# A change to a kernel

A Trainium2 kernel in Tile for eight cores. Each change is traced through the code before it is run; then its result is given, and at the end why.

## The inputs

From the reference program:

~~~python
D_MODEL = 1024
BATCH = 1
SEQ = 2048
DEPTH = 1
CTX_LEN = 256
GRID_W = 64
ATT_HEADS = 8
ATT_KV_HEADS = 2
ATT_GROUP = ATT_HEADS // ATT_KV_HEADS
ATT_HEAD_DIM = 64
ATT_WIDTH = ATT_HEADS * ATT_HEAD_DIM
ATT_KV_WIDTH = ATT_KV_HEADS * ATT_HEAD_DIM
AXIS_DIM = ATT_HEAD_DIM // 2
ROPE_THETA = 10000.0
Q_BLOCK = 128
HG_HEADS = 4
HG_HEAD_DIM = 128
HG_WIDTH = HG_HEADS * HG_HEAD_DIM
MIX_WIDTH = ATT_WIDTH + HG_WIDTH
CHUNK = 64
D_FF = ((8 * D_MODEL // 3 + 255) // 256) * 256
EPS = 1e-6
IN_SIZES = (ATT_WIDTH, ATT_KV_WIDTH, ATT_KV_WIDTH, HG_WIDTH, HG_WIDTH, HG_WIDTH, HG_WIDTH, HG_WIDTH)
IN_COLS = sum(IN_SIZES)
IN_SPLIT_IDX = tuple(int(v) for v in np.cumsum(IN_SIZES)[:-1])
kernel_name = "hymba_gqa_hgrn2_prefix_dit_block"
_drawn_inputs = setup_float32
def setup_float32(seed: int = 0) -> dict:
    key = jax.random.key(0)
    ks = jax.random.split(key, 17)
    nrm = lambda k, shape, s: jax.random.normal(k, shape, jnp.float32) * s
    return {
        "x": nrm(ks[0], (BATCH, SEQ, D_MODEL), 1.0),
        "c": nrm(ks[1], (BATCH, D_MODEL), 1.0),
        "ctx": nrm(ks[2], (BATCH, CTX_LEN, D_MODEL), 1.0),
        "c_ctx": nrm(ks[3], (D_MODEL,), 1.0),
        "w_mod": nrm(ks[4], (DEPTH, D_MODEL, 6 * D_MODEL), 0.5 * D_MODEL ** -0.5),
        "b_mod": nrm(ks[5], (DEPTH, 6 * D_MODEL), 0.02),
        "g_norm1": 1.0 + nrm(ks[6], (DEPTH, D_MODEL), 0.02),
        "w_in": nrm(ks[7], (DEPTH, D_MODEL, IN_COLS), D_MODEL ** -0.5),
        "g_q": 1.0 + nrm(ks[8], (DEPTH, ATT_HEAD_DIM), 0.02),
        "g_k": 1.0 + nrm(ks[9], (DEPTH, ATT_HEAD_DIM), 0.02),
        "lb_raw": nrm(ks[10], (DEPTH + 1, 2, HG_WIDTH), 0.5),
        "g_hg": 1.0 + nrm(ks[11], (DEPTH, HG_HEAD_DIM), 0.02),
        "w_out": nrm(ks[12], (DEPTH, MIX_WIDTH, D_MODEL), MIX_WIDTH ** -0.5),
        "g_norm2": 1.0 + nrm(ks[13], (DEPTH, D_MODEL), 0.02),
        "w_gu": nrm(ks[14], (DEPTH, D_MODEL, 2 * D_FF), D_MODEL ** -0.5),
        "w_down": nrm(ks[15], (DEPTH, D_FF, D_MODEL), D_FF ** -0.5),
        "g_final": 1.0 + nrm(ks[16], (D_MODEL,), 0.02),
    }
def setup_float32(seed=0):
    import zlib
    import numpy as np
    out = dict(_drawn_inputs(seed))
    spreads = {}
    factors = {'ctx': 8.0,
     'c_ctx': 7.014,
     'g_norm1': 8.0,
     'g_q': 8.0,
     'g_k': 8.0,
     'lb_raw': 8.0,
     'g_hg': 8.0,
     'g_norm2': 8.0,
     'g_final': 2.861}
    for name, (base, spread) in spreads.items():
        noise = np.random.default_rng([zlib.crc32(name.encode()), seed]).standard_normal(out[name].shape)
        drawn = base * np.exp(spread * noise) if base else spread * noise
        out[name] = __import__('jax').numpy.asarray(drawn.astype(out[name].dtype))
    for name, factor in factors.items():
        out[name] = (out[name] * factor).astype(out[name].dtype)
    return out
def setup_inputs():
    return {k: jnp.asarray(v).astype(jnp.bfloat16) for k, v in setup_float32(0).items()}
~~~

## The kernel

This version passes the check below. Parts that the changes do not touch are left out, as marked.

~~~python
import ml_dtypes
import numpy as np
import concourse.bass as bass
from concourse import mybir
from concourse.libnrt import CoreAddress, get_dma_mask_from_physical, logical_to_physical_core_id
F32 = mybir.dt.float32
BF = mybir.dt.bfloat16
U8 = mybir.dt.uint8
I32 = mybir.dt.int32
ALU = mybir.AluOpType
ACT = mybir.ActivationFunctionType
AX = mybir.AxisListType
# ... lines 13 to 29 left out
def _masks():
    s = np.arange(128)
    out = np.zeros((128, 7, 2, 64), np.uint8)
    for li in range(7):
        m = 1 << li
# ... lines 35 to 37 left out
        out[:, li, 0] = same(s, second) & (((s // m) % 2) == 0)[:, None]
        out[:, li, 1] = same(s, first) & (((s // m) % 2) == 1)[:, None]
    return out
def kernel(tc, ins, outs):
    nc = tc.nc
    out = outs[0]
    V, S, G, PE, SY = nc.vector, nc.scalar, nc.gpsimd, nc.tensor, nc.sync
# ... lines 45 to 50 left out
    ins = {k: v[tuple(slice(None) for _ in v.shape)] for k, v in ins.items()}
# ... lines 52 to 60 left out
    with es:
# ... lines 62 to 64 left out
        def psum_split(nbig, nsmall):
            if psum:
                psum.pop("cm").close()
            st = ExitStack()
            kw = dict(reuse_waits="tile") if psum else {}
            psum["cm"] = st
            n = "%d%d" % (nbig, nsmall)
            psum["b"] = st.enter_context(tc.psum_pool(name="psb" + n, bufs=nbig, **kw))
# ... lines 73 to 79 stand in the diff
            return pool.tile(shape, dt, name=name, tag=share.get(name, name))
        def big(shape=(128, 1024), dt=F32):
            return psum["b"].tile(list(shape), dt, name="big", tag="big")
        def small(shape=(128, 512), dt=F32):
            return psum["s"].tile(list(shape), dt, name="sm", tag="sm")
        def rsq(dst, src, n, tag, pool):
            xe = pool.tile([128, n], F32, name=tag + "xe", tag=tag + "xe")
            y = pool.tile([128, n], F32, name=tag + "y", tag=tag + "y")
            t = pool.tile([128, n], F32, name=tag + "t", tag=tag + "t")
            V.tensor_scalar(xe[:], src, EPS, None, op0=ALU.add)
            V.tensor_scalar(t[:].bitcast(I32), xe[:].bitcast(I32), 1, None, op0=ALU.logical_shift_right)
            V.tensor_scalar(y[:].bitcast(I32), t[:].bitcast(I32), -1.0, float(0x5F3759DF), op0=ALU.mult, op1=ALU.add)
            for it in range(2):
                V.tensor_tensor(t[:], y[:], y[:], op=ALU.mult)
                V.scalar_tensor_tensor(t[:], t[:], 0.5, xe[:], op0=ALU.mult, op1=ALU.mult)
                V.scalar_tensor_tensor(y[:] if it < 1 else dst, t[:], 1.5, y[:], op0=ALU.subtract, op1=ALU.mult)
        def dep(a, b, sync=False):
            kind = mybir.DependencyClass.Sync if sync else mybir.DependencyClass.NoSync
            tc.add_manual_dep(a.ins, b.ins.name, mybir.DependencyInfo(kind, mybir.DependencyReason.DATA), reason="order")
        def wchunk():
            return wp.tile([128, 4096], BF, name="w", tag="w")
        pp = es.enter_context(tc.sbuf_pool(name="pp", bufs=4))
        pa_cm = tc.sbuf_pool(name="pa", bufs=1)
        pa = pa_cm.__enter__()
# ... lines 104 to 106 left out
        ident = T([128, 128], BF, "identb")
        identb = ident
        S.dma_start(out=ident[:], in_=ident_d[:, :])
        wm = T([128, 8, 768], BF, "wm", pa)
        wmv = wmod_d.rearrange("(k p) c -> p k c", p=128)
        for i in range(4):
            SY.dma_start(out=wm[:, 2 * i:2 * i + 2, :], in_=wmv[:, 2 * i:2 * i + 2, :])
        xt = T([128, 2, 1024], BF, "xt")
        S.dma_start(out=xt[:], in_=x_d.rearrange("(t p) d -> p t d", p=128))
        pr = T([64, 128], BF, "pr", pa)
        G.dma_start(out=pr[0:6, :], in_=ins["b_mod"].rearrange("o (r p) -> (o r) p", p=128))
        G.dma_start(out=pr[6:14, :], in_=ins["g_norm1"].rearrange("o (r p) -> (o r) p", p=128))
        G.dma_start(out=pr[14:22, :], in_=ins["g_norm2"].rearrange("o (r p) -> (o r) p", p=128))
        G.dma_start(out=pr[22:38, :], in_=ins["lb_raw"].rearrange("l d (h p) -> (l d h) p", p=128))
        G.dma_start(out=pr[38:39, :], in_=ins["g_hg"])
        ct = T([128, 2, 1024], BF, "ct", pa)
        SY.dma_start(out=ct[:], in_=ctx_d.rearrange("(t p) d -> p t d", p=128))
# ... lines 124 to 129 left out
        G.dma_start(out=gqk[:, 0, :], in_=ins["g_q"].partition_broadcast(128))
        G.dma_start(out=gqk[:, 1, :], in_=ins["g_k"].partition_broadcast(128))
# ... lines 132 to 134 left out
        masks = T([128, 7, 2, 64], U8, "masks", pa)
# ... lines 136 to 138 left out
        def load(dst, src):
            d = SY.dma_start(out=dst, in_=src)
            if len(stream) >= 2:
                dep(d, stream[-2], True)
            elif gate_on[0] is not None:
                dep(d, gate_on[0], True)
            stream.append(d)
        def load_halves(dst, src, n):
            for a in range(0, n, n // 2):
                load(dst[:, a:a + n // 2], src[:, a:a + n // 2])
        wts = {}
        def load_in():
# ... lines 151 to 154 left out
            wts["q"] = win_chunk(0)
            wts["ff"] = win_chunk(1792)
            wts["fb"] = win_chunk(2304)
            wts["hq"] = win_chunk(768)
            load(masks[:], mask_d[:, :, :, :])
# ... lines 160 to 163 left out
            wts["ctx"] = wctx
            wts["hi"] = win_chunk(1280)
            wts["g"] = win_chunk(2816)
            load(gfin[:], ins["g_final"].rearrange("(o d) -> o d", o=1).partition_broadcast(128))
        def load_out():
            wo = [wchunk() for _ in range(2)]
            for hf in range(2):
                load(wo[0][64 * hf:64 * hf + 64, :].rearrange("p (j c) -> p j c", j=4),
                     wout_d[256 * hf:256 * hf + 256, :].rearrange("(j p) c -> p j c", p=64))
            load(wo[1][:].rearrange("p (j c) -> p j c", j=4),
                 wout_d[512:1024, :].rearrange("(j p) c -> p j c", p=128))
            wts["o"] = [w[:].rearrange("p (j c) -> p j c", j=4) for w in wo]
# ... lines 176 to 187 left out
        S.preload_act_table_set("silu_and_others")
# ... lines 189 to 199 left out
        for _ in range(22):
# ... lines 201 to 222 left out
        b2 = T([128, 9], F32, "b2", pa)
# ... lines 224 to 226 left out
        a2 = T([128, 9], F32, "a2", pa)
# ... lines 228 to 279 left out
        order = ExitStack()
        order.enter_context(tc.manual_schedule(engines={mybir.EngineType.PE}))
# ... lines 282 to 286 left out
        for t_ in (KM, KC):
# ... lines 288 to 291 left out
        for t_ in (VM, VC):
            G.memset(t_[:, :, 64:128], 1.0)
        def rope(dst, src, nh, qk, tt, rstd, tag):
            t1 = T([128, nh, 64], F32, tag + "t1", pa)
            t2 = T([128, nh, 2, 2, 16], F32, tag + "t2", pa)
# ... lines 297 to 309 left out
        def keys(nm):
# ... lines 311 to 315 left out
            kv = T([128, 2, 256], F32, "kv" + nm, pa)
            S.activation(kv[:], pk[:, :, 0:256], ACT.Copy)
            rk = T([128, 2, 2], F32, "rk" + nm, pa)
            sq = T([128, 2, 2, 64], F32, "ksq", pa)
# ... lines 320 to 336 left out
            def finish():
                pt = small((128, 256), BF)
                for tt in range(2):
                    PE.transpose(pt[:, tt * 128:(tt + 1) * 128], kr[:, tt, :], identb[:])
# ... lines 341 to 344 left out
        wq_v = wts["q"][:].rearrange("p (k c) -> p k c", k=8)
        QA = [[T([128, 4, 128], BF, "QA%d%d" % (g, tt)) for tt in range(2)] for g in range(2)]
        for tt in range(2):
            G.memset(QA[1][tt][0:64, :, :], 0.0)
            G.memset(QA[0][tt][64:128, :, :], 0.0)
        def queries(tt, pq, qsb):
            rq = T([128, 8], F32, "rq%d" % tt, pa)
            sq = T([128, 8, 64], F32, "qsq", pa)
            S.activation(sq[:], qsb[:, tt, :].rearrange("p (n d) -> p n d", n=8), ACT.Square, scale=0.125)
            V.tensor_reduce(rq[:], sq[:], axis=AX.X, op=ALU.add)
            rsq(rq[:], rq[:], 8, "q", pa)
            qp = T([128, 4, 2, 64], BF, "qp%d" % tt, pa)
            rope(qp[:].rearrange("p j g d -> p g j d"), qsb[:, tt, :], 8, 0, tt, rq[:], "q")
            def finish():
                pt = small((128, 4, 128), BF)
                for j in range(4):
                    PE.transpose(pt[:, j, :], qp[:, j].rearrange("p g d -> p (g d)"), identb[:])
                S.activation(QA[0][tt][0:64, :, :], pt[0:64, :, :], ACT.Copy)
                S.activation(QA[1][tt][64:128, :, :], pt[64:128, :, :], ACT.Copy)
            return finish
        qsb = T([128, 2, 512], F32, "qsb", pa)
        def q_proj(tt):
            pq = small((128, 512))
            for k in range(8):
                PE.matmul(pq[:], lhsT=hT["x"][:, k, tt * 128:(tt + 1) * 128], rhs=wq_v[:, k, :],
                          start=(k == 0), stop=(k == 7))
            S.activation(qsb[:, tt, :], pq[:], ACT.Copy)
            return queries(tt, pq, qsb)
        tanhs = []
        def chan_proj(w, done):
            wv = wts[w][:].rearrange("p (k c) -> p k c", k=8)
            for hp in range(2):
                p = small((128, 2, 256))
                for h in range(2):
                    c = (2 * hp + h) * 128
                    for k in range(8):
                        PE.matmul(p[:, h, :], lhsT=wv[:, k, c:c + 128], rhs=hT["x"][:, k, :],
                                  start=(k == 0), stop=(k == 7))
                        yield
                done(hp, p)
        FG = T([128, 8, 256], F32, "FG", pa)
        Kd = T([128, 8, 256], BF, "Kd", pa)
        def decay_proj(d):
            tf = T([128, 4, 256], F32, "tf", pa)
            def done(hp, p):
                tanhs.append(S.activation(tf[:, 2 * hp:2 * hp + 2, :], p[:], ACT.Tanh, scale=0.5))
                for h in (2 * hp, 2 * hp + 1):
                    u = d * 4 + h
                    S.activation(FG[:, u, :], tf[:, h, :], ACT.Identity, scale=b2[:, u:u + 1], bias=a2[:, u:u + 1])
                    G.tensor_scalar(Kd[:, u, :], tf[:, h, :], nb2[:, u:u + 1], b2[:, u:u + 1], op0=ALU.mult, op1=ALU.add)
            yield from chan_proj("ff" if d == 0 else "fb", done)
        sgt = T([128, 4, 256], BF, "sgt")
        Sc = T([128, 128], F32, "Sc", pa)
        gates = [T([128, 1024], BF, "gate%d" % gi) for gi in range(2)]
        ghg = T([128, 1], F32, "ghg")
        icx = T([128, 2, 128], BF, "icx", pa)
        tcx = T([128, 256], F32, "tcx", pa)
        Q0 = T([128, 4, 256], BF, "Q0", pa)
        VI = T([128, 2, 512], BF, "VI", pa)
        def ctx_proj():
            pf = small((128, 256))
            wctx = wts["ctx"]
            for k in range(8):
                PE.matmul(pf[:], lhsT=wctx[:, k, 0:128], rhs=hT["c"][:, k, :], start=(k == 0), stop=(k == 7))
                yield
            tanhs.append(S.activation(tcx[:], pf[:], ACT.Tanh, scale=0.5))
            pi = small((128, 2, 128))
            for tt in range(2):
                for k in range(8):
                    PE.matmul(pi[:, tt, :], lhsT=hT["c"][:, k, tt * 128:(tt + 1) * 128], rhs=wctx[:, k, 128:256],
                              start=(k == 0), stop=(k == 7))
                    yield
            S.activation(icx[:], pi[:], ACT.Copy)
        def gate_silu(dst, w):
            def done(hp, p):
                tanhs.append(S.activation(dst[:, 2 * hp:2 * hp + 2, :], p[:], ACT.Silu))
            yield from chan_proj(w, done)
        def val_proj():
            whi_v = wts["hi"][:].rearrange("p (k c) -> p k c", k=8)
            for tt in range(2):
                p = small((128, 512))
                for k in range(8):
                    PE.matmul(p[:], lhsT=hT["x"][:, k, tt * 128:(tt + 1) * 128], rhs=whi_v[:, k, :],
                              start=(k == 0), stop=(k == 7))
                    yield
                    yield
                S.activation(VI[:, tt, :], p[:], ACT.Copy)
        def gate_rows():
# ... lines 433 to 435 left out
            for gi in range(2):
                for hf in range(2):
                    p = small((128, 4, 128))
                    for k in range(4):
                        c = gi * 8 + hf * 4 + k
                        PE.matmul(p[:, k, :], lhsT=gcol[:, c:c + 1].to_broadcast([128, 128]), rhs=identb[:],
                                  start=True, stop=True)
                    S.activation(gates[gi][:, hf * 512:hf * 512 + 512], p[:].rearrange("p k c -> p (k c)"), ACT.Copy)
# ... lines 444 to 453 stand in the diff
            m = 1
            while m <= 128:
                n = 256 // (2 * m)
                tv = Tc[:].rearrange("p (n two) -> p n two", two=2)
                kv4 = kcx[:].rearrange("p d (n two m) -> p d n two m", two=2, m=m)
                G.tensor_tensor(kv4[:, 0, :, 0, :], kv4[:, 0, :, 0, :], tv[:, :, 1:2].to_broadcast([128, n, m]), op=ALU.mult)
                G.tensor_tensor(kv4[:, 1, :, 1, :], kv4[:, 1, :, 1, :], tv[:, :, 0:1].to_broadcast([128, n, m]), op=ALU.mult)
                if m < 128:
                    Tn = T([128, n], F32, "Tc%d" % m, pa)
                    G.tensor_tensor(Tn[:], tv[:, :, 0], tv[:, :, 1], op=ALU.mult)
                    Tc = Tn
# ... lines 465 to 477 stand in the diff
            S.activation(Sc[:], psc[:], ACT.Copy)
            yield
        c0 = 128.0 ** -0.5
        OS = T([128, 4, 256], F32, "OS")
        QS = T([128, 8, 256], BF, "QS")
        SR = T([128, 8, 128], BF, "SR")
# ... lines 484 to 561 stand in the diff
                for si in range(2):
                    PE.matmul(p[:, u, :], lhsT=KT[:, si, u, :], rhs=VI[:, si, h * 128:(h + 1) * 128],
# ... lines 564 to 571 stand in the diff
            yield
# ... lines 573 to 584 stand in the diff
            for d in range(2):
                V.tensor_copy(chain[d][:, 7 * d, :], Sc[:])
            for i in range(7):
                for a, b, d in ((i, i + 1, 0), (7 - i, 6 - i, 1)):
                    V.scalar_tensor_tensor(chain[d][:, b, :], chain[d][:, a, :], Dr[:, a:a + 1],
                                           RS[:, a, 0:128], op0=ALU.mult, op1=ALU.add)
            SI = T([128, 8, 128], BF, "SI", pa)
            V.tensor_scalar(chain[0][:], chain[0][:], flag[:, 0:1], None, op0=ALU.mult)
            lastg[0] = V.scalar_tensor_tensor(SI[:], chain[1][:], flag[:, 1:2], chain[0][:], op0=ALU.mult, op1=ALU.add)
            with tc.collective(replica_groups=GROUPS, shared_outs=[SR[:]], sems=1) as cc:
                inc = cc.remote_dma_broadcast_einops(SR[:], SI[:], remote_sem=cc.sems[0], rearrange="R P S F -> S P R F")
                cc.wait_inc(cc.sems[0], inc, acquire=[SR[:]])
            yield
        def keyK(kt, g, rows):
            if kt < 16:
                r, tt = kt // 2, kt % 2
                return KG[rows, r, g * 256 + tt * 128: g * 256 + tt * 128 + 128]
            return KC[rows, g, (kt - 16) * 128:(kt - 15) * 128]
        def keyV(kt, g):
            if kt < 16:
                r, tt = kt // 2, kt % 2
                return VG[:, r, tt * 192 + g * 64: tt * 192 + g * 64 + 128]
            return VC[:, kt - 16, g * 64: g * 64 + 128]
        attT = [T([128, 4, 128], BF, "attT%d" % tt) for tt in range(2)]
        half = (slice(0, 64), slice(64, 128))
        NZ = [T([128, 4, 128], BF, "NZ%d" % tt) for tt in range(2)]
        for tt in range(2):
            G.memset(NZ[tt][:], 0.0)
        mxs = {}
        def pass1_chunk(tt, j, c):
            p = big((128, 2, 512))
            for g in range(2):
                lq = QA[g][tt][half[g], j, :]
                if c < 4:
                    rk_ = KG[half[g], 2 * c:2 * c + 2, g * 256:(g + 1) * 256]
                    PE.matmul(p[:, g, :].rearrange("p (r t) -> p r t", r=2), lhsT=lq, rhs=rk_, start=True, stop=True)
                else:
                    PE.matmul(p[:, g, 0:256], lhsT=lq, rhs=KC[half[g], g, :], start=True, stop=True)
            V.tensor_reduce(mxs[tt, j][:, :, c:c + 1], p[:] if c < 4 else p[:, :, 0:256], axis=AX.X, op=ALU.max)
        def pass1_main(tt):
            for j in range(4):
                mxs[tt, j] = pp.tile([128, 2, 5], F32, name="mx", tag="mx")
                for c in range(4):
                    pass1_chunk(tt, j, c)
                    yield
        def pass1_end(tt):
            for j in range(4):
                pass1_chunk(tt, j, 4)
                for g in range(2):
                    col = 64 * (1 - g)
                    last = V.tensor_reduce(NZ[tt][:, j, col:col + 1], mxs[tt, j][:, g, :], axis=AX.X, op=ALU.max, negate=True)
                yield
            ps = small((128, 4, 128), BF)
            for j in range(4):
                dep(PE.transpose(ps[:, j, :], NZ[tt][:, j, :], identb[:]), last)
            S.activation(QA[0][tt][64:65, :, :], ps[64:65], ACT.Copy)
# ... lines 641 to 677 stand in the diff
            while gens:
                for g_ in list(gens):
                    try:
                        next(g_)
                    except StopIteration:
                        gens.remove(g_)
        def seq(*gens):
            for g_ in gens:
                yield from g_
        def every(n, g_):
            for _ in g_:
                for _ in range(n):
                    yield
        def step(g_, n):
            for _ in range(n):
                if next(g_, False) is False:
                    return
        q_finish = [q_proj(0), q_proj(1)]
        d0 = decay_proj(0)
        step(d0, 24)
# ... lines 698 to 705 left out
            cc.wait_inc(cc.sems[0], i1, acquire=[KG[:]])
            cc.wait_inc(cc.sems[1], i2, acquire=[VG[:]])
        step(d0, 100)
        trans1("c", 1)
        q_finish[0]()
        kc_finish = keys("c")
        run(decay_proj(1))
# ... lines 713 to 752 stand in the diff
                PE.matmul(p[:, i, :], lhsT=onesb[:], rhs=o2[:, i * 512:(i + 1) * 512], start=True, stop=True)
            rso = T([128, 1024], F32, "rso", pb)
            dep(S.activation(rso[:], p[:].rearrange("p i c -> p (i c)"), ACT.Ln, bias=epst[:]), pre[0])
            S.activation(rso[:], rso[:], ACT.Exp, scale=-0.5)
            V.tensor_tensor(rso[:], rso[:], OSf, op=ALU.mult)
            V.scalar_tensor_tensor(hgT[:].rearrange("p h t -> p (h t)"), rso[:], ghg[:],
                                   sgt[:].rearrange("p h t -> p (h t)"), op0=ALU.mult, op1=ALU.mult)
            yield
        x1 = T([128, 2, 1024], F32, "x1", pb)
        h2 = [T([128, 8, 128], BF, "h2%d" % tt, pb) for tt in range(2)]
        ms2 = T([128, 4], F32, "ms2", pb)
        wo_v = wts["o"]
        def post(tt):
            p = big((128, 2, 512))
# ... lines 767 to 776 stand in the diff
            S.activation(jk[:], x1[:, tt, :], ACT.Square, scale=1.0 / 32, accum_out=ms2[:, tt:tt + 1])
            rsq(ms2[:, tt:tt + 1], ms2[:, tt:tt + 1], 1, "n2", pb)
            xs2 = T([128, 1024], BF, "xs2%d" % tt, pb)
            V.tensor_scalar(xs2[:], x1[:, tt, :], ms2[:, tt:tt + 1], None, op0=ALU.mult)
            yield
            for kq in range(2):
                ps = small((128, 4, 128), BF)
                for k4 in range(4):
                    k = kq * 4 + k4
                    PE.transpose(ps[:, k4, :], xs2[:, k * 128:(k + 1) * 128], identb[:])
                for k4 in range(4):
                    k = kq * 4 + k4
                    if k4 % 2 == 0:
                        V.tensor_scalar(h2[tt][:, k, :], ps[:, k4, :], A2[:, k:k + 1], modv[:, 24 + k, 0:1],
                                        op0=ALU.mult, op1=ALU.add)
                    else:
                        S.activation(h2[tt][:, k, :], ps[:, k4, :], ACT.Identity,
                                     scale=A2[:, k:k + 1], bias=modv[:, 24 + k, 0:1])
            yield
# ... lines 796 to 802 stand in the diff
            p = big((128, 2, 2, 256))
            for f in range(2):
                for s in range(2):
                    for tt in tts:
                        for k in range(8):
                            PE.matmul(p[:, f, s, tt * 128:tt * 128 + 128], lhsT=wgu[i][:, k, s, f * 128:(f + 1) * 128],
                                      rhs=h2[tt][:, k, :], start=(k == 0), stop=(k == 7))
            ts_ = slice(tts[0] * 128, tts[-1] * 128 + 128)
# ... lines 811 to 821 stand in the diff
            gu(i, [0, 1])
        for i in range(6):
# ... lines 824 to 829 stand in the diff
            G.memset(og[:, tt], 0.0)
        sq_set = S.preload_act_table_set("sqrt_and_friends")
        dep(sq_set, silus[-1])
        out_v = out[0].rearrange("(r t p) d -> t p r d", t=2, p=128)
        pieces = ([slice(0, 128)], [slice(32 * i, 32 * i + 32) for i in range(4)])
        segs = (slice(0, 512), slice(512, 768), slice(768, 1024))
        with tc.collective(replica_groups=GROUPS, shared_outs=[og[:]], sems=5) as cc:
            for tt in range(2):
                y = T([128, 1024], F32, "y%d" % tt, pb)
                sh = T([128, 4], F32, "sh%d" % tt, pb)
                rstd = T([128, 2], F32, "rstd%d" % tt, pb)
                for si, sl in enumerate(segs):
                    p = (big((128, 512)) if si == 0 else small((128, 256)))
                    for k in range(22):
                        PE.matmul(p[:], lhsT=act[:, k, tt * 128:(tt + 1) * 128],
                                  rhs=wdn[k // 4][:, k % 4, sl], start=(k == 0), stop=(k == 21))
                    V.tensor_tensor(y[:, sl], p[:], x1[:, tt, sl], op=ALU.add)
                    jk = T([128, 1024], BF, "jk", pb)
                    dep(S.activation(jk[:, sl], y[:, sl], ACT.Square, scale=1.0 / 32, accum_out=sh[:, si:si + 1]), sq_set)
                    if si == 0:
                        G.tensor_tensor(y[:, sl], y[:, sl], gfin[:, sl], op=ALU.mult)
                    if si == 1:
                        V.scalar_tensor_tensor(sh[:, 3:4], sh[:, 0:1], EPS, sh[:, 1:2], op0=ALU.add, op1=ALU.add)
                dep(S.activation(rstd[:, 0:1], sh[:, 2:3], ACT.Sqrt, bias=sh[:, 3:4]), sq_set)
                V.reciprocal(rstd[:, 1:2], rstd[:, 0:1])
                dep(S.activation(ofin[:, tt, segs[0]], y[:, segs[0]], ACT.Copy, scale=rstd[:, 1:2]), sq_set)
                for sl in segs[1:]:
                    V.scalar_tensor_tensor(ofin[:, tt, sl], y[:, sl], rstd[:, 1:2], gfin[:, sl], op0=ALU.mult, op1=ALU.mult)
                for arm in tc.SwitchCoreId([mybir.EngineType.Pool], n=128):
                    rank = arm.logical % 8
                    first = logical_to_physical_core_id(arm.logical - rank, 0)
                    for i, rows in enumerate(pieces[tt]):
                        sem = cc.sems[i + tt]
                        if rank:
                            to = CoreAddress.from_physical(first)
                            cc.remote_dma(og[rows, tt, rank, :], ofin[rows, tt, :], remote_sem=sem, pid=to.pnc,
                                          routing_id=to.rid,
                                          dma_engine_mask=get_dma_mask_from_physical(int(arm) % 128, first))
                        else:
# ... lines 869 to 872 left out
                            cc.wait_inc(sem, total, acquire=[og[rows, tt]])
                SY.dma_start(out=out_v[tt][:, 0, :], in_=ofin[:, tt, :])
                for rows in pieces[tt]:
                    SY.dma_start(out=out_v[tt][rows, 1:8, :], in_=og[rows, tt, 1:8, :])
~~~

## The check

Each version is built for the chip and then run in the instruction-level simulator with its race detector on. The run must end, and the outputs must be finite and agree with the reference within bounds. A version can fail by a data race, a semaphore race, a deadlock, NaN or inf, wrong values, a read of memory that it has not written, or a refusal by the build. The simulator fills memory that was never written with NaN and refuses most reads of bytes that still belong to an earlier tile. Tile gives a tile its slot at its first write; tiles of one tag take their slots in the order in which the code first writes them, while other ready work may be reordered; a deadlock over slots is found when the kernel is built. The race detector takes semaphore waits and drains, with what follows from them, as order. Queue order serves between TensorE's matmuls and transposes, except in the row-tile case below; on another engine it does not order a compute instruction's write after an earlier compute instruction's read, whatever the distance. It also counts as data races, when nothing orders them, two engines on one PSUM bank and 32-partition quadrant, reads included; two matmuls from different row tiles of one tiling mode into one bank and quadrant; and two Pool instructions in which different Q7 cores both read or both write the same 16 partitions, the cores being counted from each operand's start partition. A wait on an engine's compute instruction covers its earlier compute instructions. Most reads of SBUF or PSUM bytes last written under another tensor's name are refused, padding included.

## Change 1, to the kernel above

~~~diff
--- before.py
+++ after.py
@@ -73,7 +73,7 @@
             psum["s"] = st.enter_context(tc.psum_pool(name="pss" + n, bufs=nsmall, **kw))
         psum_split(2, 4)
         es.callback(lambda: psum["cm"].close())
-        share = {"FG": "wm", "Am": "xsx", "Qd": "xsc", "KT": "ct", "chain0": "hTc", "chain1": "qsb", "Tl1": "tf",
+        share = {"FG": "wm", "Am": "xsx", "KT": "ct", "chain0": "hTc", "chain1": "qsb", "Tl1": "tf",
                  "SL": "qt1", "RS": "qt2", "SI": "qsq", "Tl2": "kvx", "VI": "junk", "Tl4": "ktmp", "tcx": "ropet",
                  "Tc0": "CG", "kcx": "kvc", "y0": "rso"}
         def T(shape, dt, name, pool=cst):
@@ -444,10 +444,10 @@
                     yield
             V.tensor_copy(ghg[:], pc[:, 38:39])
         ksel = T([128, 256], BF, "ksel", pa)
-        ktmp = T([128, 256], F32, "ktmp", pa)
         def ctx_chain():
+            ktmp = T([128, 256], F32, "ktmp", pa)
             Tc = T([128, 256], F32, "Tc0", pa)
-            G.tensor_scalar(Tc[:], tcx[:], b2[:, 8:9], a2[:, 8:9], op0=ALU.mult, op1=ALU.add)
+            dep(G.tensor_scalar(Tc[:], tcx[:], b2[:, 8:9], a2[:, 8:9], op0=ALU.mult, op1=ALU.add), lastg[0])
             kcx = T([128, 2, 256], F32, "kcx", pa)
             for d in range(2):
                 G.tensor_scalar(kcx[:, d, :], tcx[:], nb2[:, 8:9], b2[:, 8:9], op0=ALU.mult, op1=ALU.add)
@@ -465,13 +465,14 @@
                 m *= 2
             G.tensor_scalar(ktmp[:], kcx[:, 0, :], flag[:, 0:1], None, op0=ALU.mult)
             G.tensor_scalar(kcx[:, 1, :], kcx[:, 1, :], flag[:, 1:2], None, op0=ALU.mult)
-            G.tensor_tensor(ksel[:], kcx[:, 1, :], ktmp[:], op=ALU.add)
+            lastg[0] = G.tensor_tensor(ksel[:], kcx[:, 1, :], ktmp[:], op=ALU.add)
         def ctx_state():
             pt = small((128, 2, 128), BF)
             for tt in range(2):
                 PE.transpose(pt[:, tt, :], ksel[:, tt * 128:(tt + 1) * 128], identb[:])
             kct = T([128, 2, 128], BF, "kct", pa)
             S.activation(kct[:], pt[:], ACT.Copy)
+            yield
             psc = small((128, 128))
             for tt in range(2):
                 PE.matmul(psc[:], lhsT=kct[:, tt, :], rhs=icx[:, tt, :], start=(tt == 0), stop=(tt == 1))
@@ -484,78 +485,81 @@
         RS = T([128, 8, 130], BF, "RS", pa)
         lastg = [None]
         def recurrence():
-            Am = T([128, 4, 512], BF, "Am", pa)
-            Qd = T([128, 8, 256], BF, "Qd", pa)
-            p = big((128, 4, 2, 128))
-            for h in range(4):
-                for si in range(2):
-                    sl = slice(si * 128, si * 128 + 128)
-                    PE.matmul(p[:, h, si, :], lhsT=Kd[:, h, sl], rhs=Q0[:, h, sl], start=True, stop=False)
-                    PE.matmul(p[:, h, si, :], lhsT=Kd[:, 4 + h, sl], rhs=Q0[:, h, sl], start=False, stop=True)
-            for si in range(2):
-                V.tensor_tensor(Am[:, :, si * 384: si * 384 + 128], p[:, :, si, :],
-                                identb[:].unsqueeze(1).to_broadcast([128, 4, 128]), op=ALU.mult)
+            Am = T([128, 4, 4, 128], BF, "Am", pa)
+            Qd = QS
+            Tm = [FG[:].rearrange("p u n -> p (u n)")]
+            m = 1
+            while m <= 128:
+                Tn = T([128, 1024 // m], F32, "Tl%d" % m, pa)
+                t2 = Tm[-1].rearrange("p (b two) -> p b two", two=2)
+                G.tensor_tensor(Tn[:], t2[:, :, 0], t2[:, :, 1], op=ALU.mult)
+                Tm.append(Tn[:])
+                m *= 2
             for d in range(2):
                 G.tensor_tensor(Qd[:, 4 * d:4 * d + 4, :], Q0[:], FG[:, 4 * d:4 * d + 4, :], op=ALU.mult)
             yield
-            Tm = FG[:].rearrange("p u n -> p (u n)")
-            li, m = 0, 1
-            while m <= 128:
+            p = big((128, 2, 4, 128))
+            for si in range(2):
+                for h in range(4):
+                    sl = slice(si * 128, si * 128 + 128)
+                    PE.matmul(p[:, si, h, :], lhsT=Kd[:, h, sl], rhs=Q0[:, h, sl], start=True, stop=False)
+                    PE.matmul(p[:, si, h, :], lhsT=Kd[:, 4 + h, sl], rhs=Q0[:, h, sl], start=False, stop=True)
+            for si in range(2):
+                V.tensor_tensor(Am[:, 1 + si], p[:, si], identb[:].unsqueeze(1).to_broadcast([128, 4, 128]), op=ALU.mult)
+            yield
+            for li in range(8):
+                m = 1 << li
                 n = 128 // m
-                if m < 128:
-                    nb = 64 // m
-                    p = big((128, 2, 2, 4, 64))
-                    for d in range(2):
+                tv = Tm[li].rearrange("p (d b two) -> p d b two", d=2, two=2)
+                if m == 128:
+                    p = big((128, 2, 4, 128))
+                    for h in range(4):
+                        PE.matmul(p[:, 1, h, :], lhsT=Kd[:, h, 0:128], rhs=Qd[:, h, 128:256], start=True, stop=True)
+                        PE.matmul(p[:, 0, h, :], lhsT=Kd[:, 4 + h, 128:256], rhs=Qd[:, 4 + h, 0:128], start=True, stop=True)
+                    S.activation(Am[:, 0:4:3], p[:], ACT.Copy)
+                for d in range(2):
+                    if m < 128:
+                        nb = 64 // m
+                        p = small((128, 2, 4, 64))
                         for si in range(2):
                             for h in range(4):
                                 u = d * 4 + h
                                 qv = Qd[:, u, si * 128:si * 128 + 128].rearrange("p (b two m) -> p b two m", two=2, m=m)
-                                PE.matmul(p[:, d, si, h, :].rearrange("p (b m) -> p b m", m=m),
+                                PE.matmul(p[:, si, h, :].rearrange("p (b m) -> p b m", m=m),
                                           lhsT=Kd[:, u, si * 128:si * 128 + 128], rhs=qv[:, :, 1 - d, :],
                                           start=True, stop=True)
-                    if m >= 32:
-                        for d in range(2):
+                        if m >= 32:
                             for b in range(nb):
                                 rows = slice(b * 2 * m + d * m, b * 2 * m + d * m + m)
                                 cols = b * 2 * m + (1 - d) * m
-                                dst = Am[rows].rearrange("p h (sq t) -> p sq h t", sq=4)[:, 0:4:3, :, cols:cols + m]
-                                S.activation(dst, p[rows, d, :, :, b * m:b * m + m], ACT.Copy)
-                    for d in range(2 if m < 32 else 0):
-                        for si in range(2):
-                            av = Am[:, :, si * 384: si * 384 + 128].rearrange("p h (b two m) -> p h b two m", two=2, m=m)
-                            mv = masks[:, li, d, :].rearrange("p (b m) -> p b m", m=m).unsqueeze(1).to_broadcast([128, 4, nb, m])
-                            V.copy_predicated(av[:, :, :, 1 - d, :], mv,
-                                              p[:, d, si, :, :].rearrange("p h (b m) -> p h b m", m=m))
-                else:
-                    p = big((128, 4, 2, 128))
-                    for h in range(4):
-                        PE.matmul(p[:, h, 0, :], lhsT=Kd[:, h, 0:128], rhs=Qd[:, h, 128:256], start=True, stop=True)
-                        PE.matmul(p[:, h, 1, :], lhsT=Kd[:, 4 + h, 128:256], rhs=Qd[:, 4 + h, 0:128], start=True, stop=True)
-                    S.activation(Am[:, :, 128:384].rearrange("p h (s t) -> p h s t", s=2), p[:], ACT.Copy)
-                tv = Tm.rearrange("p (d b two) -> p d b two", d=2, two=2)
-                for d in range(2):
+                                S.activation(Am[rows, 1:3, :, cols:cols + m], p[rows, :, :, b * m:b * m + m], ACT.Copy)
+                        else:
+                            av = Am[:, 1:3].rearrange("p s h (b two m) -> p (s h) b two m", two=2, m=m)
+                            mv = masks[:, li, d, :].rearrange("p (b m) -> p b m", m=m).unsqueeze(1).to_broadcast([128, 8, nb, m])
+                            V.copy_predicated(av[:, :, :, 1 - d, :], mv, p[:].rearrange("p s h (b m) -> p (s h) b m", m=m))
                     qv = Qd[:, 4 * d:4 * d + 4, :].rearrange("p u (b two m) -> p (u b) two m", two=2, m=m)
                     kv = Kd[:, 4 * d:4 * d + 4, :].rearrange("p u (b two m) -> p (u b) two m", two=2, m=m)
                     sh = [128, 4 * n, m]
+                    lastg[0] = G.tensor_tensor(kv[:, :, d, :], kv[:, :, d, :],
+                                               tv[:, d, :, 1 - d:2 - d].to_broadcast(sh), op=ALU.mult)
                     qe = V if d == 0 else G
                     lq_ = qe.tensor_tensor(qv[:, :, 1 - d, :], qv[:, :, 1 - d, :],
                                            tv[:, d, :, d:d + 1].to_broadcast(sh), op=ALU.mult)
-                    lastv = lq_ if d == 0 else lastv
-                    lastg[0] = G.tensor_tensor(kv[:, :, d, :], kv[:, :, d, :],
-                                               tv[:, d, :, 1 - d:2 - d].to_broadcast(sh), op=ALU.mult)
-                Tn = T([128, 8 * n], F32, "Tl%d" % (m), pa)
-                t2 = Tm.rearrange("p (b two) -> p b two", two=2)
-                G.tensor_tensor(Tn[:], t2[:, :, 0], t2[:, :, 1], op=ALU.mult)
-                Tm = Tn[:]
-                li += 1
-                m *= 2
-                yield
+                    if d == 0:
+                        lastv = lq_
+                    else:
+                        lastg[0] = lq_
+                    if d == 1 or m < 128:
+                        yield
+            ctx_chain()
+            yield
             KT = T([128, 2, 8, 128], BF, "KT", pa)
             for si in range(2):
                 pt = small((128, 8, 128), BF)
                 for u in range(8):
                     PE.transpose(pt[:, u, :], Kd[:, u, si * 128:si * 128 + 128], identb[:])
                 S.activation(KT[:, si], pt[:], ACT.Copy)
+                yield
             p = big((128, 8, 128))
             for u in range(8):
                 h = u % 4
@@ -564,8 +568,8 @@
                               start=(si == 0), stop=(si == 1))
             SL = T([128, 8, 130], BF, "SL", pa)
             S.activation(SL[:, :, 0:128], p[:], ACT.Copy)
-            dep(V.tensor_copy(SL[:, :, 128:129], Tm.unsqueeze(2)), lastv)
-            V.tensor_tensor(SL[:, :, 129:130], Tm.unsqueeze(2), SL[:, :, 128:129], op=ALU.subtract)
+            dep(V.tensor_copy(SL[:, :, 128:129], Tm[-1].unsqueeze(2)), lastv)
+            V.tensor_tensor(SL[:, :, 129:130], Tm[-1].unsqueeze(2), SL[:, :, 128:129], op=ALU.subtract)
             with tc.collective(replica_groups=GROUPS, shared_outs=[RS[:]], sems=1) as cc:
                 inc = cc.remote_dma_broadcast_einops(RS[:], SL[:], remote_sem=cc.sems[0], rearrange="R P S F -> S P R F")
                 cc.wait_inc(cc.sems[0], inc, acquire=[RS[:]])
@@ -573,12 +577,11 @@
             p = big((128, 4, 256))
             for h in range(4):
                 for si in range(2):
-                    PE.matmul(p[:, h, :], lhsT=VI[:, si, h * 128:(h + 1) * 128], rhs=Am[:, h, si * 256:si * 256 + 256],
-                              start=(si == 0), stop=(si == 1))
+                    PE.matmul(p[:, h, :].rearrange("p (s t) -> p s t", s=2), lhsT=VI[:, si, h * 128:(h + 1) * 128],
+                              rhs=Am[:, 1 - si:4 - si:2, h, :], start=(si == 0), stop=(si == 1))
             S.activation(OS[:], p[:], ACT.Copy, scale=c0)
-            V.tensor_copy(QS[:], Qd[:])
+            yield
         def states():
-            yield
             chain = [T([128, 8, 128], F32, "chain%d" % d, pa) for d in range(2)]
             Dr = T([128, 8], F32, "Dr", pa)
             V.tensor_tensor(Dr[:].unsqueeze(2), RS[:, :, 128:129], RS[:, :, 129:130], op=ALU.add)
@@ -641,37 +644,46 @@
             S.activation(QA[1][tt][0:1, :, :], ps[0:1], ACT.Copy)
             yield
         pre = []
-        marks = {}
-        def pass2(tt, g):
-            if not pre:
-                pre.append(S.preload_act_table_set("natural_log_exp_and_others"))
-                for t_ in tanhs:
-                    dep(pre[0], t_)
-            rows = slice(0, 128)
-            rq_ = QA[g][tt][rows, :, :]
-            po = small((128, 512))
-            prev = None
-            for kp in range(9):
-                p = big((128, 2, 512))
+        pos = T([128, 512], F32, "pos")
+        exps = []
+        def attend(units):
+            pre.append(S.preload_act_table_set("natural_log_exp_and_others"))
+            for t_ in tanhs:
+                dep(pre[0], t_)
+            pend, po = None, None
+            def weigh():
+                nonlocal po
+                tt, g, kp, pt_ = pend
+                if kp == 0:
+                    po = small((128, 512))
                 for i in range(2):
-                    marks[tt, g, kp] = PE.matmul(p[:, i, :], lhsT=keyK(2 * kp + i, g, rows), rhs=rq_, start=True, stop=True)
-                pt_ = pp.tile([128, 2, 512], BF, name="P", tag="P")
-                dep(S.activation(pt_[:], p[:], ACT.Exp, scale=0.125), pre[0])
-                if prev is not None:
+                    kt = 2 * kp + i
+                    PE.matmul(po[:], lhsT=keyV(kt, g), rhs=pt_[:, i, :], start=(kt == 0), stop=(kt == 17))
+                if kp == 8:
+                    rec_ = pp.tile([128, 512], F32, name="rec", tag="tg")
+                    oth = half[1 - g]
+                    if tt == 0:
+                        S.activation(pos[:], po[:], ACT.Copy)
+                        S.activation(rec_[half[g], :], pos[oth, :], ACT.Ln)
+                    else:
+                        S.activation(rec_[half[g], :], po[oth, :], ACT.Ln)
+                        V.tensor_copy(pos[half[g], :], po[half[g], :])
+                    exps.append(S.activation(rec_[half[g], :], rec_[half[g], :], ACT.Exp, scale=-1.0))
+                    V.tensor_tensor(attT[tt][half[g], :, :].rearrange("p j t -> p (j t)"),
+                                    pos[half[g], :], rec_[half[g], :], op=ALU.mult)
+            for tt, g in units:
+                rq_ = QA[g][tt][:]
+                for kp in range(9):
+                    p = big((128, 2, 512))
                     for i in range(2):
-                        kt = 2 * (kp - 1) + i
-                        PE.matmul(po[:], lhsT=keyV(kt, g), rhs=prev[:, i, :], start=(kt == 0), stop=False)
-                prev = pt_
-                yield
-            for i in range(2):
-                kt = 16 + i
-                PE.matmul(po[:], lhsT=keyV(kt, g), rhs=prev[:, i, :], start=False, stop=(kt == 17))
-            rec = pp.tile([128, 512], F32, name="rec", tag="tg")
-            oth = half[1 - g]
-            dep(S.activation(rec[half[g], :], po[oth, :], ACT.Ln), pre[0])
-            S.activation(rec[half[g], :], rec[half[g], :], ACT.Exp, scale=-1.0)
-            V.tensor_tensor(attT[tt][half[g], :, :].rearrange("p j t -> p (j t)"),
-                            po[half[g], :], rec[half[g], :], op=ALU.mult)
+                        PE.matmul(p[:, i, :], lhsT=keyK(2 * kp + i, g, slice(0, 128)), rhs=rq_, start=True, stop=True)
+                    pt_ = pp.tile([128, 2, 512], BF, name="P", tag="P")
+                    dep(S.activation(pt_[:], p[:], ACT.Exp, scale=0.125), pre[0])
+                    yield
+                    if pend is not None:
+                        weigh()
+                    pend = (tt, g, kp, pt_)
+            weigh()
             yield
         def run(*gens):
             gens = list(gens)
@@ -713,40 +725,46 @@
         rec = seq(recurrence(), ctx_state(), states())
         def fill():
             yield from gate_silu(Q0, "hq")
+            next(rec)
             q_finish[1]()
             kc_finish()
             yield from ctx_proj()
-            ctx_chain()
-            next(rec)
             yield from val_proj()
             yield from gate_silu(sgt, "g")
             yield from gate_rows()
         fl = fill()
-        for p1 in (pass1_main(0), pass1_end(0)):
-            for _ in p1:
-                step(fl, 6)
+        for u, _ in enumerate(seq(pass1_main(0), pass1_end(0))):
+            step(fl, 6 if u < 10 else 5)
+            if u >= 9 and u % 5 != 4:
+                next(rec)
         step(fl, 1000)
-        order.close()
         psum_split(3, 2)
-        run(seq(pass2(0, 0), pass2(0, 1)), every(2, rec), seq(pass1_main(1), pass1_end(1)))
+        att = attend([(0, 0), (0, 1), (1, 0), (1, 1)])
+        p1 = seq(pass1_main(1), pass1_end(1))
+        for i in range(18):
+            next(att)
+            step(p1, 2 if i % 4 == 1 else 1)
+            if i % 5 != 4:
+                step(rec, 1)
+        step(rec, 100)
         load_out()
         wgu = [load_gu(i) for i in range(11)]
         wdn = [load_dn(i) for i in range(6)]
         for j in range(8):
-            dep(V.tensor_tensor(wts["o"][j // 4][:, j % 4, :], wts["o"][j // 4][:, j % 4, :], gates[0][:], op=ALU.mult),
-                lastg[0])
+            lastg[0] = G.tensor_tensor(wts["o"][j // 4][:, j % 4, :], wts["o"][j // 4][:, j % 4, :], gates[0][:], op=ALU.mult)
         pa_cm.__exit__(None, None, None)
         pb = es.enter_context(tc.sbuf_pool(name="pb", bufs=1, reuse_waits="tile"))
         hgT = T([128, 4, 256], BF, "hgT", pb)
         def readout():
             p = big((128, 4, 256))
             for h in range(4):
-                dep(PE.matmul(p[:, h, :], lhsT=SR[:, h, :], rhs=QS[:, h, :], start=True, stop=False), marks[1, 1, 0])
+                PE.matmul(p[:, h, :], lhsT=SR[:, h, :], rhs=QS[:, h, :], start=True, stop=False)
                 PE.matmul(p[:, h, :], lhsT=SR[:, 4 + h, :], rhs=QS[:, 4 + h, :], start=False, stop=True)
             V.scalar_tensor_tensor(OS[:], p[:], c0, OS[:], op0=ALU.mult, op1=ALU.add)
             o2 = T([128, 1024], BF, "o2", pb)
             OSf = OS[:].rearrange("p h t -> p (h t)")
-            S.activation(o2[:], OSf, ACT.Square)
+            V.tensor_tensor(o2[:], OSf, OSf, op=ALU.mult)
+            yield
             yield
             p = big((128, 2, 512))
             for i in range(2):
@@ -767,10 +785,10 @@
             for hf in range(2):
                 for k in range(8):
                     lt = hgT[:, k, tt * 128:(tt + 1) * 128] if k < 4 else attT[tt][:, k - 4, :]
-                    mm = PE.matmul(p[:, hf, :], lhsT=lt, rhs=wo_v[1 if k < 4 else 0][:, k % 4, hf * 512:(hf + 1) * 512],
+                    PE.matmul(p[:, hf, :], lhsT=lt, rhs=wo_v[1 if k < 4 else 0][:, k % 4, hf * 512:(hf + 1) * 512],
                               start=(k == 0), stop=(k == 7))
-                    if tt == 0:
-                        dep(mm, marks[1, 1, 6])
+                    if k % 4 == 3 and tt == 0:
+                        yield
                 sl = slice(hf * 512, hf * 512 + 512)
                 V.tensor_tensor(x1[:, tt, sl], p[:, hf, :], xt[:, tt, sl], op=ALU.add)
             jk = T([128, 1024], BF, "jk", pb)
@@ -796,7 +814,6 @@
         def pause(n):
             for _ in range(n):
                 yield
-        run(seq(pass2(1, 0), pass2(1, 1)), seq(pause(12), readout(), pause(4), post(0)))
         act = T([128, 22, 256], BF, "act", pb)
         silus = []
         def gu(i, tts):
@@ -811,11 +828,20 @@
             n = 128 * len(tts)
             tg = pp.tile([128, 2, 256], F32, name="tg", tag="tg")
             silus.append(S.activation(tg[:, :, 0:n], p[:, :, 0, ts_], ACT.Silu))
+            dep(silus[-1], exps[-1])
             V.tensor_tensor(act[:, 2 * i:2 * i + 2, ts_], tg[:, :, 0:n], p[:, :, 1, ts_], op=ALU.mult)
-        run(post(1))
+        side = seq(pause(3), readout(), pause(3), post(0))
+        for i in range(17):
+            next(att)
+            step(side, 1)
+        step(side, 100)
+        next(att)
+        post1 = post(1)
+        next(post1)
         NE = 3
         for i in range(NE):
             gu(i, [0])
+        step(post1, 100)
         for i in range(NE):
             gu(i, [1])
         for i in range(NE, 11):
@@ -824,6 +850,7 @@
             n = 4 if i < 5 else 2
             for k in range(n):
                 V.tensor_tensor(wdn[i][:, k, :], wdn[i][:, k, :], gates[1][:], op=ALU.mult)
+        order.close()
         ofin = T([128, 2, 1024], BF, "ofin", pb)
         og = T([128, 2, 8, 1024], BF, "og", pb)
         for tt in range(2):
~~~

### Trace

1. The diff, hunk by hunk.
 - `share`: `"Qd": "xsc"` is dropped.
 - `ctx_chain`: `ktmp` (tag shared with `Tl4`) is created inside it, the first Pool op gets a dep on `lastg[0]`, and its last op sets `lastg[0]`.
 - `ctx_state`: one more `yield`.
 - `recurrence`: `Am` becomes `[128, 4, 4, 128]`, `Qd = QS`, all `Tl*` are computed first, levels use one `small` bank per direction, and `ctx_chain()` is called near the end.
 - Output matmuls: rhs is `Am[:, 1 - si:4 - si:2, h, :]`, and the QS copy is gone. `states` loses its leading yield.
 - `pass2` becomes `attend(units)`, with `pos`, `exps` and an inner `weigh`.
 - Driver: new step counts, `order.close()` moves to the end, and the `wts["o"]` multiply moves to Pool.
 - `readout`/`post`: marks are gone, and yields and a DVE square are added.
 - `gu` gets a dep on `exps[-1]`; the tail steps `att`, `side` and `post1` by hand.

2. Is the new `Am` layout consistent? The diagonal goes to `Am[:, 1 + si]`, so block 1 is (s0,t0) and block 2 is (s1,t1). At m = 128, `p[:, 1, h]` is Kd 0:128 against Qd 128:256, and `Am[:, 0:4:3]` places it in block 3 as (s0,t1); block 0 is (s1,t0). The rhs for si = 0 takes blocks 1 and 3, giving t0 then t1. For si = 1 it takes blocks 0 and 2, again t0 then t1. The layout matches the old column order.

3. Are the level tiles legal? `small((128, 2, 4, 64))` is 512 fp32, which is 2 KiB and one bank. Each group there is one matmul with `start=True, stop=True`, so a cleared bit costs nothing. In the diagonal tile, each start is followed at once by its own accumulate before the next start in that bank, so the zero-region rule of the Trainium skill's PSUM page does no harm.
 At m = 32, d = 1, rows start at 32 and 96; at m = 64, at 0 or 64. In `av`, strides of 512 (s) and 128 (h) merge into 8 steps of 128, and the mask is broadcast to `[128, 8, nb, m]`, which equals the shape of p.

4. Does computing every `Tl*` first change values? `Tm[0]` is FG with 2048 columns, and `Tl1` has 1024, down to `Tl128` with 8. Level li reads `Tm[li]`, and `Tm[-1]` is `Tl128`, as before. FG is not written afterwards. The updates for d = 0 touch only Kd and Qd rows 0:4, while the d = 1 matmuls read rows 4:8. Values agree.

5. Does the `ktmp` tag block? `Tl4` is first written at the start of `recurrence` and last read at li = 3. `ktmp` is first written in `ctx_chain()`, after li = 7, so the slot can be free by then. Both are 256 fp32. `lastg[0]` is a Pool instruction by that time, not None.

6. Are the inputs of `ctx_chain` written? The first `next(rec)` sits in `fill` after `gate_silu(Q0, "hq")`, 32 yields in, so at u = 5 with 6 steps each. The loop's own `next(rec)` starts at u = 10.
 There are 16 + 5 = 21 trips, and u = 10..13, 15..18 and 20 give 9, so 10 rec steps in all. Recurrence has 2 + 14 + 1 = 17 yields before `ctx_chain()`. That call therefore comes after `step(fl, 1000)`, when `tcx`, `icx` and `VI` have been emitted. No StopIteration arises from `next(rec)`.

7. Can the `small` slots lock with two buffers? `po` holds one from kp 0 to kp 8; level tiles, KT, `ctx_state` and `pass1_end` rotate through the other. Each of those is read by ScalarE or VectorE copies that wait on no later PE instruction. No cycle is visible in the printed lines.

8. How often must `att` be stepped? In `attend`, each of 4 units × 9 kp emits score matmuls and the Exp, then `yield`; only on resumption come `weigh()` for the previous `pend` and `pend = (tt, g, kp, pt_)`. That is 36 yields. After the loop stand a last `weigh()` and a 37th `yield`.
 - Next 1 stops at (0,0), kp 0, with `pend` None.
 - Next 2 resumes, sets `pend` to kp 0, and stops at kp 1.
 - Next 3 weighs kp 0.
 - In general, next n leaves entries 1 to n − 2 weighed.
 - Next 20 weighs entry 18, which is (0,1), kp 8, and so finishes `attT[0]`.
 - Next 37 would weigh entry 35 and then entry 36.

9. How often is it stepped? `for i in range(18): next(att)` gives 18, `for i in range(17): next(att)` brings it to 35, and the single `next(att)` after `step(side, 100)` makes 36. The printed tail then goes to `post1 = post(1)` and never touches `att` again.
 Next 36 resumes from yield 35, weighs entry 34 ((1,1), kp 6), sets `pend` to entry 35, emits entry 36's scores and Exp, and stops. Entries 35 and 36, kp 7 and 8 of unit (1,1), are never weighed.

10. What does that omit? The `if kp == 8` branch is the only place that writes `attT[tt][half[g], :, :]`. For (1,1) that is `attT[1][64:128]`. Unit (1,0), kp 8 is entry 27, weighed at next 29, so rows 0:64 are written.
 Could another line write rows 64:128? `attT` is created by `T(...)` with no memset, and the printed memsets cover NZ, QA, og and V tiles. No printed line after its creation writes it except this branch; the left-out lines after it belong to the K/V gather and to the output collective.

11. Who reads them? `next(post1)` runs `lt = ... attT[tt][:, k - 4, :]` with tt = 1, k = 4..7, over all 128 partitions as lhsT. Rows 64:128 contract against `wo_v[0]`, so the matmul reads bytes never written. The tile has its slot from the lower half's write, and its tag `attT1` is its own in the printed `share`, so no earlier tile's data is expected there; memory starts as NaN. No wait can repair this, since the writer was never emitted.

12. Is `post(0)` safe? `side` has 3 pause yields, 3 in `readout` and 3 more pauses, so `post(0)` starts on the tenth step, at next 28. `attT[0]` was complete at next 20.

13. The other new operands. `pos[oth]` to `rec_[half[g]]` on ScalarE starts at 0 or 64. The VectorE product reads `pos[half[g]]` and `rec_[half[g]]`, which share a start quadrant. The Pool multiply on `wts["o"]` stays in SBUF. `dep(silus[-1], exps[-1])` finds (1,0)'s exp, so it is not empty; it is merely earlier than the last exp intended. The unread final P tiles block nothing printed.

14. Weighing. The layout, level and slot changes close. The step count does not: 36 resumptions of a generator that needs 37 leave `attT[1][64:128]` without a writer, on every core and every schedule, and `post(1)` reads it. The forecast is a read of never-written memory. It could alternatively be reported as NaN.

Verdict before the run: it reads memory that it has not written, or goes out of bounds (chance of passing: 3 in 100).

### Result

The version read memory that it had not written, or went out of bounds.

~~~text
concourse.bass_interp.WorkerFailure: Worker process crashed during simulation: 1 (exit code 1), 2 (exit code 1), 3 (exit code 1), 4 (exit code 1), 5 (exit code 1), 6 (exit code 1), 7 (exit code 1), 8 (exit code 1)
Worker 1 raised RuntimeError: Attempt to read data for sbuf tensor attT1_452 (id: 92) accessed memory that's partially uninitialized
(The other workers' errors are in this exception's `raised`, and on stderr.)
~~~

## Trying a fix

Steps 8 to 11 found this: `attT1_452` is `attT[1]`, partially uninitialized because 36 resumptions never weigh (1,1), kp 7 and 8, so rows 64:128 lack their writer. A repair must exhaust `att` before `next(post1)`; draining it there also makes `exps[-1]` the last exp.

~~~diff
--- before.py
+++ after.py
@@ -836,5 +836,5 @@
             step(side, 1)
         step(side, 100)
-        next(att)
+        step(att, 100)
         post1 = post(1)
         next(post1)
~~~

The drain gives resumption 36, then 37 with both last `weigh()` calls, and stops quietly at exhaustion. All of `attT[1]` is then written before `post(1)` is emitted. The last `po` group closes and its `small` slot is released; the `rec_` tile takes a `tg` slot before the first `gu`. No new memory is needed. What remains is a fault in the tail or a race that the early stop hid. Chance of passing: 87 in 100.

The patched version passed the check.

The pass confirms that draining `att` before `post1` supplies the missing writer; the patched version was not run on a chip. The patch cures the fault and gives up no part of the change. "A repair must exhaust `att`" is too strong: the 37th resumption already emits the last `weigh()`, so a second `next(att)` before `next(post1)` would also put the writer ahead of its reader.

## Why change 1 failed

The deciding rule is Python generator counting in the code: what stands after the last yield inside a loop is emitted only by one resumption more than the loop has yields. Before the change, `pass2` was driven by `run`, which resumes each generator until StopIteration, so its trailing matmuls and product were always emitted. On a chip the fault would stand too: the writing instructions are not in the program, so TensorE would contract whatever those SBUF bytes hold.

The trace in hindsight. Steps 8 to 11 decided it, and they hold. Steps 7 and 10 rested partly on left-out lines.

To carry over. When a generator emits work after a yield, count the resumptions that its drivers make: that work needs one more than the yields that stand before it, or a driver that runs to StopIteration. Check also that the work is emitted before the first reader of what it writes.
